# A change to a kernel

A Trainium2 kernel in Tile. Each change is traced through the code before it is run; then its result is given, and at the end why.

## The inputs

From the reference program:

~~~python
D_MODEL = 1024
BATCH = 1
SEQ = 2048
DEPTH = 1
PLE_DIM = 256
MIX_WIDTH = D_MODEL
GDN_WIDTH = MIX_WIDTH // 2
HGRN_WIDTH = MIX_WIDTH - GDN_WIDTH
HEAD_DIM = 128
GDN_HEADS = GDN_WIDTH // HEAD_DIM
HGRN_HEADS = HGRN_WIDTH // HEAD_DIM
CONV_WIDTH = 4
GDN_CHUNK = 64
HGRN_CHUNK = 16
D_FF = 4 * D_MODEL
EPS = 1e-6
OFF_GDN_QKV = 0
OFF_GDN_Z = OFF_GDN_QKV + 3 * GDN_WIDTH
OFF_GDN_A = OFF_GDN_Z + GDN_WIDTH
OFF_GDN_B = OFF_GDN_A + GDN_HEADS
OFF_HG_F = OFF_GDN_B + GDN_HEADS
OFF_HG_I = OFF_HG_F + HGRN_WIDTH
OFF_HG_Q = OFF_HG_I + HGRN_WIDTH
OFF_HG_G = OFF_HG_Q + HGRN_WIDTH
IN_COLS = OFF_HG_G + HGRN_WIDTH
kernel_name = 'hymba_gdn_hgrn2_sandwich_ple'
_drawn_inputs = setup_inputs
def setup_inputs(seed: int = 0) -> dict:
    key = jax.random.key(seed)
    ks = jax.random.split(key, 20)
    f32 = jnp.float32
    nrm = lambda k, shape, scale: scale * jax.random.normal(k, shape, f32)
    gain = lambda k, shape: 1.0 + 0.02 * jax.random.normal(k, shape, f32)
    return {
        'x': jax.random.normal(ks[0], (BATCH, SEQ, D_MODEL), f32),
        'p': jax.random.normal(ks[1], (DEPTH, BATCH, SEQ, PLE_DIM), f32),
        'pre_mix_norm': gain(ks[2], (DEPTH, D_MODEL)),
        'w_in': nrm(ks[3], (DEPTH, D_MODEL, IN_COLS), D_MODEL ** -0.5),
        'gdn_conv': nrm(ks[4], (DEPTH, CONV_WIDTH, 3 * GDN_WIDTH), CONV_WIDTH ** -0.5),
        'gdn_a_log': jnp.log(jax.random.uniform(ks[5], (DEPTH, GDN_HEADS), f32, 1.0, 16.0)),
        'gdn_dt_bias': nrm(ks[6], (DEPTH, GDN_HEADS), 0.1),
        'gdn_norm': gain(ks[7], (DEPTH, HEAD_DIM)),
        'hgrn_lb_logits': nrm(ks[8], (DEPTH, HGRN_WIDTH), 1.0),
        'hgrn_norm': gain(ks[9], (DEPTH, HEAD_DIM)),
        'w_out': nrm(ks[10], (DEPTH, MIX_WIDTH, D_MODEL), MIX_WIDTH ** -0.5),
        'post_mix_norm': gain(ks[11], (DEPTH, D_MODEL)),
        'pre_mlp_norm': gain(ks[12], (DEPTH, D_MODEL)),
        'w_mlp_up': nrm(ks[13], (DEPTH, D_MODEL, D_FF), D_MODEL ** -0.5),
        'w_mlp_down': nrm(ks[14], (DEPTH, D_FF, D_MODEL), D_FF ** -0.5),
        'post_mlp_norm': gain(ks[15], (DEPTH, D_MODEL)),
        'w_ple_proj': nrm(ks[16], (DEPTH, PLE_DIM, D_MODEL), PLE_DIM ** -0.5),
        'ple_norm': gain(ks[17], (DEPTH, D_MODEL)),
        'w_ple_gate': nrm(ks[18], (DEPTH, D_MODEL, D_MODEL), D_MODEL ** -0.5),
    }
def setup_inputs(seed=0):
    import zlib
    import numpy as np
    out = dict(_drawn_inputs(seed))
    spreads = {}
    factors = {'gdn_a_log': 4.188,
     'gdn_dt_bias': 8.0,
     'gdn_norm': 21.2,
     'hgrn_norm': 15.867,
     'post_mix_norm': 10.544,
     'pre_mlp_norm': 14.339,
     'post_mlp_norm': 18.501,
     'ple_norm': 36.394}
    for name, (base, spread) in spreads.items():
        noise = np.random.default_rng([zlib.crc32(name.encode()), seed]).standard_normal(out[name].shape)
        drawn = base * np.exp(spread * noise) if base else spread * noise
        out[name] = __import__('jax').numpy.asarray(drawn.astype(out[name].dtype))
    for name, factor in factors.items():
        out[name] = (out[name] * factor).astype(out[name].dtype)
    return out
~~~

## The kernel

This version passes the check below. Parts that the changes do not touch are left out, as marked.

~~~python
from contextlib import ExitStack
from functools import partial
import numpy as np
import concourse.bass as bass
import concourse.tile as tile
from concourse import mybir
from concourse._compat import with_exitstack
F32 = mybir.dt.float32
F32R = mybir.dt.float32r
BF16 = mybir.dt.bfloat16
U32 = mybir.dt.uint32
AF = mybir.ActivationFunctionType
ALU = mybir.AluOpType
AX = mybir.AxisListType
PSUM = bass.MemoryType.PSUM
DRAM = bass.MemoryType.DRAM
P = 128
T = 2048
D = 1024
KD = D // P
QT = 512
NQ = T // QT
NC = QT // P
FF = 4096
PLE = 256
EPS = 1e-6
LEVELS = (1, 2, 4, 8, 16, 32, 64)
SB = 32
NB = P // SB
GR = P // (NC * NB)
GC = SB // GR
R_PREMIX, R_POSTMIX, R_PREMLP, R_POSTMLP, R_PLE = 0, 8, 16, 24, 32
R_GNORM, R_HNORM, R_LB, R_CONV = 40, 41, 42, 46
N_ROWS = R_CONV + 48
C_IDENT, C_NEG, C_UNIT, C_MASK = 0, 1, 3, 4
N_CONST = C_MASK + len(LEVELS)
OUT_STEPS = (1, 5) + tuple(range(7, 15)) + (15, 25)
MLP_STEPS = (1, 5) + tuple(range(7, 25, 2))
A_STEPS = ((3, 6, 7, 8, 9, 10, 12, 14) + tuple(range(16, 24)) + (24, 26, 28, 30, 32, 34, 36)
           + tuple(range(38, 50)) + (50, 52, 54, 56, 57, 58, 60, 61))
I_STEPS = (22,)
B_STEPS = (24, 26, 28, 30, 32, 34, 36, 38, 40, 42, 43, 44, 45, 46, 48, 50, 52, 53, 54, 56, 57)
A_AHEAD = (-8, -6)
A_LAST = (A_STEPS[:16] + (24, 25, 27, 28, 29, 30, 31) + tuple(range(32, 44))
          + (44, 46, 48, 49, 50, 51, 53, 54))
B_LAST = tuple(range(24, 38)) + (39, 41, 42, 43, 44, 46, 47)
LAST = 44
def constants():
    j = np.arange(P)[:, None]
    i = np.arange(P)[None, :]
    c = np.zeros((P, N_CONST, P), np.float32)
    c[:, C_IDENT] = (i == j)
    c[:, C_NEG] = np.where(j <= i, 0.0, -1e30)
    c[:, C_NEG + 1] = np.where((NB - 1 - j // SB) * SB + j % SB <= i, 0.0, -1e30)
# ... lines 55 to 63 left out
def trunk(ctx, tc, x, xT, pT, vecs, w_in, w_ab, gdn_a_log, gdn_dt_bias, w_out, w_up, w_down,
          w_ple, w_gate, consts, out):
    nc = tc.nc
    V, S, G, PE = nc.vector, nc.scalar, nc.gpsimd, nc.tensor
    cp = ctx.enter_context(tc.tile_pool(name="cp", bufs=1))
    ra = ctx.enter_context(tc.tile_pool(name="ra", bufs=10))
    wctx = ctx.enter_context(ExitStack())
    wp = wctx.enter_context(tc.tile_pool(name="wp", bufs=3, side="right"))
    st = ctx.enter_context(tc.tile_pool(name="st", bufs=2))
    sm = ctx.enter_context(tc.tile_pool(name="sm", bufs=3))
    dr = ctx.enter_context(tc.tile_pool(name="dr", bufs=1, space=DRAM))
    pm = ctx.enter_context(tc.tile_pool(name="pm", bufs=2, space=PSUM))
    pp = ctx.enter_context(tc.tile_pool(name="pp", bufs=4, space=PSUM))
    ph = pp
    po = ctx.enter_context(tc.tile_pool(name="po", bufs=2, space=PSUM))
    def bank(name, pool=None):
        return (pool or pm).tile([P, QT], F32, tag="ps", name=name)
    def blk(c):
        return slice(c * P, (c + 1) * P)
    mixers = ctx.enter_context(ExitStack())
    cm = mixers.enter_context(tc.tile_pool(name="cm", bufs=1))
    cst = cm.tile([P, N_CONST, P], F32, name="cst")
    rows = cp.tile([N_ROWS, P], F32, name="rows")
    dec = cp.tile([4, 2], F32, name="dec")
    ident = cst[:, C_IDENT, :]
    negm = cst[:, C_NEG : C_NEG + 2, :]
    unit = cst[:, C_UNIT, :].rearrange("p (g i) -> p g i", i=SB)
    mask = [cst[:, C_MASK + n, : P if n else P // 2] for n in range(len(LEVELS))]
    cols = cp.tile([P, N_ROWS], F32, name="cols")
    ple_w = cp.tile([P, KD], F32, name="ple_w")
    def col(r):
        return cols[:, r : r + 1]
    lg = cols[:, R_LB : R_LB + 4]
    bounds = cp.tile([P, 5, 4], F32, name="bounds")
    lb, lb1, ha, hna, hb = (bounds[:, i] for i in range(5))
    nexpa = cp.tile([4, 1], F32, name="nexpa")
    def vectors():
        ps = bank("ps_rows", pp)
        PE.transpose(ps[:, :N_ROWS], rows, ident[:N_ROWS, :N_ROWS])
        V.tensor_copy(cols, ps[:, :N_ROWS])
# ... lines 104 to 114 left out
    mhalf = cp.tile([P, NC], F32, name="mhalf")
    V.memset(mhalf, -0.5)
    one = cm.tile([P, P], F32, name="one")
    ones = cp.tile([P, P], F32R, name="ones")
    V.memset(one, 1.0)
    V.tensor_copy(ones, one)
    def rsqrt(v):
        G.tensor_tensor(v, v, mhalf, ALU.pow)
    def split(t, eng, raw):
        S.activation(t[:, 0], raw, AF.Copy)
        eng.tensor_tensor(t[:, 1], raw, t[:, 0], ALU.subtract)
    def weights(name, src, k=KD):
        w = wp.tile([P, 2, k, P], F32R, tag="whl", name=f"w_{name}")
        raw = wp.tile([P, k, P], F32, tag="raw", name=f"raw_{name}", bufs=2)
        nc.sync.dma_start(raw, src)
        split(w, G, raw)
        return w
    cached, sumd = {}, {}
    def keep(key, w):
        c = dr.tile([P, 2 * KD * P], F32, name=f"cache_{key}")
        nc.sync.dma_start(c, w.bitcast(F32).rearrange("p h k n -> p (h k n)"))
        cached[key] = c
    def reload(key, name):
        w = wp.tile([P, 2, KD, P], F32R, tag="whl", name=f"w_{name}")
        nc.sync.dma_start(w.bitcast(F32).rearrange("p h k n -> p (h k n)"), cached[key])
        return w
    def gemm(ps, terms):
        n = len(terms)
        for i, (a, b) in enumerate(terms):
            PE.matmul(ps, a, b, start=i == 0, stop=i == n - 1)
    def project(ps, w, xt):
        terms = []
        for k, xk in enumerate(xt):
            terms += [(w[:, 0, k, :], xk[:, 0, :]), (w[:, 0, k, :], xk[:, 1, :]), (w[:, 1, k, :], xk[:, 0, :])]
        gemm(ps, terms)
    def operand(pool, src, name, scale=None, rsb=None, raw=None, stage=None):
        if raw is None:
            raw = stage.tile([P, QT], F32, tag="ld", name=f"raw_{name}", bufs=2)
            nc.sync.dma_start(raw, src)
        if scale is not None:
            V.scalar_tensor_tensor(raw, raw, scale, rsb, ALU.mult, ALU.mult)
        t = pool.tile([P, 2, QT], F32R, tag="ring", name=name)
        split(t, V, raw)
        return t
    def plain(t):
        return t[:, 1].bitcast(F32)
    def split_in_place(t):
        S.activation(t[:, 0], plain(t), AF.Copy)
        V.tensor_tensor(t[:, 1], plain(t), t[:, 0], ALU.subtract)
    def squares(acc, src, k, name, eng=V):
        if acc is None:
            acc = st.tile([P, QT], F32, tag="acc", name=f"acc_{name}", bufs=3)
            S.activation(acc, src, AF.Square)
        else:
            sq = st.tile([P, QT], F32, tag="sq", name=f"sq_{name}_{k}", bufs=1)
            S.activation(sq, src, AF.Square)
            eng.tensor_tensor(acc, acc, sq, ALU.add)
        return acc
    def spread(m, name):
        rd = dr.tile([1, QT], F32, name=f"rd_{name}")
        nc.sync.dma_start(rd.rearrange("o (p n) -> (o p) n", n=NC), m)
        return rd
    def spread_load(rd, name, pool=None, tag="rsb", bufs=2):
        rsb = (pool or st).tile([P, QT], F32, tag=tag, name=f"rsb_{name}", bufs=bufs)
        nc.sync.dma_start(rsb, rd.broadcast_to([P, QT]))
        return rsb
    def row_norm(acc, scale, eps, name):
        out = []
        for _ in norm_steps(acc, scale, eps, name, out.append):
            pass
        return out[0]
    def tok(q):
        return slice(q * QT, (q + 1) * QT)
    mixd = [[dr.tile([P, QT], F32, name=f"mixd{q}_{k}") for k in range(KD)] for q in range(NQ)]
    h1d = [[dr.tile([P, QT], F32, name=f"h1d{q}_{k}") for k in range(KD)] for q in range(NQ)]
    h2d = [[dr.tile([P, QT], F32, name=f"h2d{q}_{k}") for k in range(KD)] for q in range(NQ)]
    ed = [[dr.tile([P, QT], F32, name=f"ed{q}_{k}") for k in range(KD)] for q in range(NQ)]
    ple_r = [None] * NQ
    def norm_steps(acc, scale, eps, name, done, pool=None):
        hl = st.tile([P, 2, QT], F32R, tag="hl", name=f"hl_{name}", bufs=1)
        split(hl, V, acc)
        yield
        ps = bank(f"nrm_{name}", pool or pp)
        PE.matmul(ps, ones, hl[:, 0, :], start=True, stop=False)
        PE.matmul(ps, ones, hl[:, 1, :], start=False, stop=True)
        row = acc[0:1, :]
        S.activation(row, ps[0:1, :], AF.Copy)
        sd = dr.tile([1, QT], F32, name=f"sd_{name}")
        nc.sync.dma_start(sd, row)
        yield
        m = sm.tile([P, NC], F32, tag="m", name=f"m_{name}")
        nc.sync.dma_start(m, sd.rearrange("o (p n) -> (o p) n", n=NC))
        yield
        V.tensor_scalar(m, m, scale, eps, ALU.mult, ALU.add)
        rsqrt(m)
        yield
        rd = dr.tile([1, QT], F32, name=f"rd_{name}")
        nc.sync.dma_start(rd.rearrange("o (p n) -> (o p) n", n=NC), m)
        done(rd)
    def stage_ple(i, name):
        raw = wp.tile([P, KD, P], F32, tag="raw", name=f"raw_{name}", bufs=2)
        nc.sync.dma_start(raw.rearrange("p (d k) n -> p d k n", k=2),
                          w_ple[4 * i : 4 * i + 4].rearrange("d p k n -> p d k n"))
        def ready(eng):
            w = wp.tile([P, 2, KD, P], F32R, tag="whl", name=f"w_{name}")
            for half in range(2):
                sl = slice(half * KD // 2, (half + 1) * KD // 2)
                split(w[:, :, sl], eng, raw[:, sl])
            return w
        return ready
    def embed_tile(q, d, w, pt, accs, pool, bufs):
        ps = bank(f"mme_{q}_{d}")
        project(ps, w[:, :, 2 * (d % 4) : 2 * (d % 4) + 2], pt)
        e = pool.tile([P, QT], F32, tag="ld", name=f"e{q}_{d}", bufs=bufs)
        S.activation(e, ps, AF.Copy)
        accs[q] = squares(accs[q], ps, d, f"e{q}")
        return lambda: nc.sync.dma_start(ed[q][d], e)
# ... lines 232 to 234 left out
    def next_pool():
        turn[0] += 1
        return ra if (turn[0] - 1) % 28 < 10 else second[0]
    xin = {}
    def mix_operands(q):
        xin[q] = []
        for k in range(KD):
            t = next_pool().tile([P, 2, QT], F32R, tag="ring", name=f"mixT{q}_{k}")
            nc.sync.dma_start(plain(t), mixd[q][k])
            split_in_place(t)
            xin[q].append(t)
            yield
    order = [(q, d) for q in range(NQ) for d in range(KD)]
    staged_out, ready, RAW = {}, {}, 3
    def stage_out(j):
        if j < len(order) and order[j][0] < RAW:
            raw = wp.tile([P, KD, P], F32, tag="raw", name=f"raw_out{j}", bufs=2)
            nc.sync.dma_start(raw, w_out[order[j][1]])
            staged_out[j] = raw
    def ready_out(j):
        if j >= len(order):
            return
        if j not in staged_out:
            ready[j] = reload(f"out{order[j][1]}", f"out{j}")
            return
        ready[j] = wp.tile([P, 2, KD, P], F32R, tag="whl", name=f"w_out{j}")
        split(ready[j], V, staged_out.pop(j))
        if order[j][0] == 0:
            keep(f"out{order[j][1]}", ready[j])
    clock, agenda = [0], {}
    def tick():
        for gen in agenda.pop(clock[0], ()):
            next(gen, None)
        clock[0] += 1
    with ExitStack() as ectx:
        es = ectx.enter_context(tc.tile_pool(name="es", bufs=1))
        with tc.manual_schedule(engines={mybir.EngineType.SP}):
            ple0 = stage_ple(0, "plea0")
            praw = [es.tile([P, 2, QT], F32, name=f"praw{q}") for q in range(2)]
            nc.sync.dma_start(praw[0], pT[:, tok(0)].rearrange("(k p) t -> p k t", p=P))
            rows4 = x[tok(0), :].rearrange("(p c) d -> p c d", c=NC)
            xs = es.tile([P, NC, D], F32, name="xs")
# ... lines 277 to 284 left out
            xraw = es.tile([P, KD, QT], F32, name="xraw")
# ... lines 286 to 291 left out
            ss = sm.tile([P, NC], F32, tag="ss", name="ss_x0")
# ... lines 293 to 297 left out
            for d in range(4):
                stores.append(embed_tile(0, d, ple[0], pts[0], accs, es, 6))
                if d == 1:
                    vectors()
            pts.append([operand(ra, None, f"pT1_{k}", raw=praw[1][:, k]) for k in range(2)])
            ple[1] = ple1(V)
            x_r[0] = spread(ss, "x0")
            rsb = spread_load(x_r[0], "x0")
            for d, q in [(d, 1) for d in range(4)] + [(d, q) for d in range(4, KD) for q in range(2)]:
                stores.append(embed_tile(q, d, ple[d // 4], pts[q], accs, es, 6))
                stores.pop(0)()
                if len(xts[0]) < KD:
                    k = len(xts[0])
                    xts[0].append(operand(ra, None, f"xt0_{k}", col(R_PREMIX + k), rsb, raw=xraw[:, k]))
            for f in stores:
                f()
    with mixers as mctx:
        mp = mctx.enter_context(tc.tile_pool(name="mp", bufs=1))
        m2 = mctx.enter_context(tc.tile_pool(name="m2", bufs=2))
        def flat(t):
            return t.rearrange("p a b -> p (a b)")
        def mt(name, tag, bufs=1, shape=(P, NC, P)):
            return mp.tile(list(shape), F32, tag=tag, name=name, bufs=bufs)
        hist = mp.tile([P, 12, 3], F32, name="hist")
        bound = mp.tile([P, 12, 3], F32, name="bound")
        V.memset(bound, 0.0)
        um = {lev: mp.tile([P, NC // 2, P], F32, name=f"um{lev}") for lev in (5, 6)}
        part = {lev: mp.tile([P, NC // 2, P], F32, name=f"part{lev}") for lev in (5, 6)}
        xt_full = mp.tile([P, NC, P], F32, name="xt_full")
# ... lines 327 to 329 left out
        for h in range(8):
            s0 = mp.tile([P, P], F32, tag=f"S{h}", name=f"S{h}_0", bufs=2)
            V.memset(s0, 0.0)
            state[h] = s0
        def x_scale(q):
            ss2 = sm.tile([P, 2, NC], F32, tag="ss2", name=f"ss2_x{q}")
            rows4 = x[tok(q), :].rearrange("(p c) d -> p c d", c=NC)
            halves, loaded = [(c, a) for c in range(NC) for a in range(2)], []
            for i in range(len(halves) + 1):
                if i < len(halves):
                    c, a = halves[i]
                    t = m2.tile([P, QT], F32, tag="ld", name=f"xs{q}_{c}_{a}", bufs=2)
                    nc.sync.dma_start(t, rows4[:, c, a * QT : (a + 1) * QT])
                    loaded.append(t)
                if i:
                    c, a = halves[i - 1]
                    t = loaded.pop(0)
                    S.activation(t, t, AF.Square, accum_out=ss2[:, a, c : c + 1])
                yield
            ss = sm.tile([P, NC], F32, tag="ss", name=f"ss_x{q}")
# ... lines 350 to 354 left out
        def stage(name, src, k=KD):
            raw = wp.tile([P, k, P], F32, tag="raw", name=f"raw_{name}", bufs=2)
            nc.sync.dma_start(raw, src)
            def ready():
                w = wp.tile([P, 2, k, P], F32R, tag="whl", name=f"w_{name}")
                split(w, V, raw)
                return w
            return ready
        def decays(ps, q):
            gb = mt(f"gb_{q}", "gb", 1, (36, QT))
            sp = m2.tile([4, QT], F32, tag="tmp", name=f"sp_{q}")
            se = m2.tile([4, QT], F32, tag="th", name=f"se_{q}")
            S.activation(sp, ps[0:4, :], AF.Identity, bias=dec[:, 1:2])
            V.memset(gb, 0.0)
            S.activation(gb[32:36, :], ps[32:36, :], AF.Tanh, scale=0.5)
            V.tensor_scalar(gb[32:36, :], gb[32:36, :], 0.5, 0.5, ALU.mult, ALU.add)
            V.scalar_tensor_tensor(se, sp, -1.0, sp, ALU.mult, ALU.max)
            S.activation(se, se, AF.Exp, scale=-1.0)
            S.activation(se, se, AF.Ln, bias=1.0)
            V.scalar_tensor_tensor(sp, sp, 0.0, se, ALU.max, ALU.add)
            V.tensor_scalar(sp, sp, nexpa, None, ALU.mult)
            for c in range(NC):
                V.tensor_tensor_scan(gb[0:4, blk(c)], one[0:4, :], sp[:, blk(c)], 0.0, ALU.mult, ALU.add)
            gd = dr.tile([4, QT], F32, name=f"gd{q}")
            decay[q] = [gd, None]
# ... lines 380 to 383 left out
            V.tensor_copy(back.rearrange("p (n b i) -> p n b i", b=NB, i=SB), odd_back(gb))
            ps = bank(f"ps_gb_{q}", ph)
            for c in range(NC):
                PE.transpose(ps[:, c * 36 : (c + 1) * 36], back[:, blk(c // 2)] if c % 2 else gb[:, blk(c)],
                             ident[:36, :36])
            gcol = sm.tile([P, NC, 36], F32, tag="gcol", name=f"gcol_{q}", bufs=2)
# ... lines 390 to 392 left out
        def boundary():
            w = cols[:, R_CONV : R_CONV + 36].rearrange("p (t j) -> p t j", t=3)
            V.tensor_tensor(bound, hist, w[:, 0, :, None].broadcast_to([P, 12, 3]), ALU.mult)
            for tap, n in ((1, 2), (2, 1)):
                t = sm.tile([P, 12, n], F32, tag="bt", name=f"bt{tap}", bufs=1)
                V.tensor_tensor(t, hist[:, :, tap:], w[:, tap, :, None].broadcast_to([P, 12, n]), ALU.mult)
                V.tensor_tensor(bound[:, :, :n], bound[:, :, :n], t, ALU.add)
        def conv_silu(ps, j, name, tag, bufs, back):
            acc = m2.tile([P, QT], F32, tag="tmp", name=f"acc_{name}")
            S.activation(acc, ps, AF.Copy, scale=col(R_CONV + 36 + j))
            S.activation(hist[:, j, :], ps[:, QT - 3 :], AF.Copy)
            for tap in range(3):
# ... lines 405 to 407 left out
            y = m2.tile([P, QT], F32, tag=tag, name=f"y_{name}", bufs=bufs)
            def last():
                if back:
                    S.activation(even(y), even(acc), AF.Silu)
                    S.activation(odd(y), odd_back(acc), AF.Silu)
                else:
                    S.activation(y, acc, AF.Silu)
            call(clock[0] + 1, last)
            return y
        def by_pair(t):
            return t.rearrange("p (n two) i -> p n two i", two=2)
        def odd_back(t):
            return t.rearrange("p (n two b i) -> p n two b i", two=2, b=NB, i=SB)[:, :, 1, ::-1]
        def odd(t):
            return t.rearrange("p (n two b i) -> p n two b i", two=2, b=NB, i=SB)[:, :, 1]
        def even(t):
            return t.rearrange("p (n two i) -> p n two i", two=2, i=P)[:, :, 0]
        def turned(src, name, pool=None):
            ps = bank(f"t_{name}", pool)
            for c in range(NC):
                PE.transpose(ps[:, blk(c)], src[:, blk(c)], ident)
            return ps
        def gate(ps, name):
            zt = m2.tile([P, QT], F32, tag="zt", name=f"zt_{name}", bufs=4)
            S.activation(zt, ps, AF.Silu)
            return zt
        def finish(q, h, pso, zt, extra, eps, n):
            og = st.tile([P, QT], F32, tag="late", name=f"og_{n}")
            sq = st.tile([P, QT], F32, tag="acc", name=f"osq_{n}", bufs=3)
            S.activation(sq, pso, AF.Square, scale=P ** -0.5)
            V.tensor_tensor(og, pso, zt, ALU.mult)
            if extra is not None:
                V.tensor_tensor(sq, sq, extra, ALU.add)
            rd = []
            yield from norm_steps(sq, 1.0, eps, n, rd.append)
            yield
            rsb = spread_load(rd[0], n)
# ... lines 445 to 449 left out
        def rows_of(g):
            return slice(g * SB, (g + 1) * SB)
        def gdn_mixer(q, h, live):
# ... lines 453 to 459 left out
            cd = sm.tile([P, NC], F32, tag="cd", name=f"cd_{n}")
            tail = sm.tile([P, NC], F32, tag="tail", name=f"tail_{n}")
# ... lines 462 to 472 left out
            ssk = sm.tile([P, NC], F32, tag="ssk", name=f"ssk_{n}")
            rk = sm.tile([P, NC], F32, tag="rk", name=f"rk_{n}")
            both_cc = sm.tile([P, 2, NC], F32, tag="cc", name=f"cc_{n}")
            cc, ncc = both_cc[:, 0], both_cc[:, 1]
            inv = sm.tile([P, NC], F32, tag="inv", name=f"inv_{n}")
            psk = turned(kT, f"k{n}", pp)
            ktail = mt(f"kt_{n}", "ktail", 2)
            for c in range(NC):
                junk = m2.tile([P, P], BF16, tag="jk", name=f"jk_{n}_{c}")
# ... lines 482 to 495 left out
            q2 = m2.tile([P, QT], F32, tag="q2", name=f"q2_{n}")
# ... lines 497 to 519 left out
            ud = dr.tile([NC, NB, SB, SB], F32, name=f"ud_{n}")
# ... lines 521 to 549 left out
            xd = dr.tile([NC, NB, SB, SB], F32, name=f"xd_{n}")
# ... lines 551 to 560 left out
            def pairs(out, lhsT, rhs):
                for p in range(2):
                    PE.matmul(out[:, p], lhsT[:, p], rhs[:, p], start=True, stop=True)
            def two(t):
                return t.rearrange("p (n two) i -> p n (two i)", two=2)
            def pair_bank(name):
                return bank(f"{name}_{n}", pp)[:, : QT // 2].rearrange("p (a i) -> p a i", a=2)
# ... lines 568 to 596 left out
            for c in range(NC):
# ... lines 598 to 600 left out
                r = m2.tile([P, P], F32, tag="r", name=f"r_{n}_{c}", bufs=1)
# ... lines 602 to 605 left out
                w = m2.tile([P, P], F32, tag="w", name=f"w_{n}_{c}")
# ... lines 607 to 610 left out
                s2 = mp.tile([P, P], F32, tag=f"S{h}", name=f"S_{n}_{c}", bufs=2)
# ... lines 612 to 617 left out
        def side(t, n, s, late):
            h = n // 2
            return bass.AP(t.tensor, t.offset + (s if late else 0),
                           [list(t.ap[0]), [h - s if late else h + s, 2], [2 * s, h // (2 * s)], [1, s]])
        def side_of_chunks(t, s, late):
            return bass.AP(t.tensor, t.offset + (s if late else 0),
                           [list(t.ap[0]), [QT // 2 - s if late else QT // 2 + s, 2], [P, 2], [2 * s, P // (2 * s)], [1, s]])
        def fold(dst, src, func, scale=1.0):
            for odd in range(2):
                t = src.rearrange("p (n two t) -> p n two t", two=2, t=P)[:, :, odd]
                S.activation(dst[:, odd * QT // 2 : (odd + 1) * QT // 2].rearrange("p (n t) -> p n t", t=P),
                             t[:, :, ::-1] if odd else t, func, scale=scale)
        def hgrn_mixer(q, h, live):
# ... lines 631 to 639 left out
            def by_half(t, s):
                return t.rearrange("p (a n s) -> p a n s", a=2, s=s)
# ... lines 642 to 650 left out
            for lev, s in enumerate(LEVELS):
# ... lines 652 to 677 left out
                if 2 * s < P:
                    keys = m2.tile([P, QT // 2], F32, tag="keys", name=f"keys_{n}_{lev}")
# ... lines 680 to 694 left out
            for c in range(NC):
# ... lines 696 to 700 left out
                s2 = mp.tile([P, P], F32, tag=f"S{4 + h}", name=f"S_{n}_{c}", bufs=2)
# ... lines 702 to 707 left out
        def to_k(ps, q, h, g, b):
            g["k"] = conv_silu(ps, 4 + h, f"kg{q}_{h}", "kT", 2, True)
        def to_q(ps, q, h, g, b):
            g["q"] = conv_silu(ps, h, f"qg{q}_{h}", "qT", 2, False)
        def to_v(ps, q, h, g, b):
            g["v"] = conv_silu(ps, 8 + h, f"vg{q}_{h}", "vT", 1, True)
        def to_z(ps, q, h, g, b):
            g["z"] = gate(ps, f"zg{q}_{h}")
        def to_f(ps, q, h, g, b):
            n = f"h{q}_{h}"
            th = m2.tile([P, QT], F32, tag="th", name=f"th_{n}")
            fold(th, ps, AF.Tanh, 0.5)
            f = m2.tile([P, QT], F32, tag="f", name=f"f_{n}", bufs=1)
            qk = m2.tile([P, 2, QT], F32, tag="qk", name=f"qk_{n}")
            S.activation(f, th, AF.Identity, scale=ha[:, h : h + 1], bias=hb[:, h : h + 1])
            S.activation(qk[:, 1], th, AF.Identity, scale=hna[:, h : h + 1], bias=ha[:, h : h + 1])
            b["f"], b["qk"] = f, qk
        def to_i(ps, q, h, g, b):
            iT = m2.tile([P, QT], F32, tag="tmp", name=f"iT_h{q}_{h}")
            fold(iT, ps, AF.Copy)
            b["i"] = iT
        def turn_i(q, h, b):
            n = f"h{q}_{h}"
            v = m2.tile([P, NC, P], F32, tag="v", name=f"v_{n}", bufs=2)
            S.activation(flat(v), turned(b.pop("i"), f"i{n}", ph), AF.Copy)
            b["v"] = v
            yield
        def to_hq(ps, q, h, g, b):
            fold(b["qk"][:, 0], ps, AF.Silu)
        def to_hg(ps, q, h, g, b):
            b["z"] = gate(ps, f"gh{q}_{h}")
        KINDS = ((4, to_k), (0, to_q), (8, to_v), (12, to_z), (16, to_f), (20, to_i), (24, to_hq), (28, to_hg))
        decay = {}
        works = []
        def at(t, gen, offsets):
            for o in offsets:
                agenda.setdefault(t + o, []).append(gen)
        def call(t, fn):
            def once():
                fn()
                yield
            at(t, once(), (0,))
        STEPS = SPT = 3
# ... lines 751 to 763 left out
        last = t + LAST
        staged, split_w = {}, {}
        def stage_work(j):
            if j < len(works) and works[j][3] == 0:
                staged[j] = stage(works[j][0], works[j][2])
        def split_work(j):
            if j < len(works):
                split_w[j] = staged.pop(j)() if j in staged else reload(works[j][1], works[j][0])
        def keep_work(j):
            if works[j][3] == 0:
                keep(works[j][1], split_w[j])
        def load_x(q):
            rsb = spread_load(x_r[q], f"x{q}", m2, "rsx", 1)
            raws = {}
            def load(k):
                raws[k] = m2.tile([P, QT], F32, tag="ld", name=f"raw_xt{q}_{k}", bufs=2)
                nc.sync.dma_start(raws[k], xT[blk(k), tok(q)])
            def scale(k):
                V.scalar_tensor_tensor(raws[k], raws[k], col(R_PREMIX + k), rsb, ALU.mult, ALU.mult)
            def ready(k):
                t = ra.tile([P, 2, QT], F32R, tag="ring", name=f"xt{q}_{k}")
                split(t, V, raws.pop(k))
                xts[q].append(t)
# ... lines 787 to 790 left out
            for k in (2, 4):
                t = wp.tile([P, 2, QT], F32, tag="raw", name=f"raw_xt{q}_{k}", bufs=2)
# ... lines 793 to 807 left out
        def down_sums(g):
            a = [wp.tile([P, 2, QT], F32, tag="raw", name=f"wd{g}_{i}", bufs=2) for i in range(2)]
# ... lines 810 to 819 left out
            for i, names in enumerate((("2", "3"), ("4", "1"))):
                c = dr.tile([P, 2 * QT], F32, name=f"sumd{g}_{i}")
# ... lines 822 to 835 left out
        with tc.manual_schedule(engines={mybir.EngineType.SP}):
# ... lines 837 to 872 left out
            def first_outs():
                for j in range(2):
                    ps = held[j] = bank(f"mmo_0_{j}")
                    w = ready.pop(j)
                    for i in range(3 * KD):
                        k, term = i // 3, i % 3
                        PE.matmul(ps, w[:, term // 2, k, :], xin[0][k][:, term % 2, :], start=i == 0, stop=i == 3 * KD - 1)
                        if i % 8 == 7:
                            yield
            outs = first_outs()
            while clock[0] <= last or len(held) < 2 or 1 in ready:
                if fill:
                    q, d = fill.pop(0)
                    new = embed_tile(q, d, ple[d // 4], pts[q], accs, m2, 2)
                    if store:
# ... lines 888 to 900 left out
    ctx.enter_context(tc.tile_pool(name="pad", bufs=1)).tile([P, 48], F32, name="pad")
    second.append(ctx.enter_context(tc.tile_pool(name="rb", bufs=18, reuse_waits="tile")))
    f2 = ctx.enter_context(tc.tile_pool(name="f2", bufs=1, reuse_waits="tile"))
    octx = ctx.enter_context(ExitStack())
    tp = octx.enter_context(tc.tile_pool(name="tp", bufs=2, reuse_waits="tile"))
    beat = [0]
    def later(gen, offsets):
        for o in offsets:
            agenda.setdefault(clock[0] + o, []).append(gen)
    def mm(ps, a, b, start, stop):
        if beat[0] % 8 == 0:
            tick()
        beat[0] += 1
        PE.matmul(ps, a, b, start=start, stop=stop)
    def product(ps, w, xt, start=True, stop=True):
        terms = []
        for wk, xk in zip(w, xt):
            terms += [(wk[0], xk[:, 0, :]), (wk[0], xk[:, 1, :]), (wk[1], xk[:, 0, :])]
        n = len(terms)
        for i, (a, b) in enumerate(terms):
            mm(ps, a, b, start and i == 0, stop and i == n - 1)
    def columns(*tiles):
        return [(t[:, 0, k, :], t[:, 1, k, :]) for t in tiles for k in range(t.shape[2])]
    def ytile(name):
        return f2.tile([P, QT], F32, tag="y", name=name, bufs=16)
    def late(src, name):
        t = st.tile([P, QT], F32, tag="late", name=name)
        nc.sync.dma_start(t, src)
        return t
    h1_r = [None] * NQ
    def rstd_steps(acc, scale, eps, name, done, pool=None, home=None, wait=False):
        hl = st.tile([P, 2, QT], F32R, tag="hl", name=f"hl_{name}", bufs=1)
        split(hl, V, acc)
        yield
        ps = bank(f"nrm_{name}", pool or pp)
        PE.matmul(ps, ones, hl[:, 0, :], start=True, stop=False)
        PE.matmul(ps, ones, hl[:, 1, :], start=False, stop=True)
        r = home() if home else st.tile([P, QT], F32, tag="rsb", name=f"r_{name}", bufs=2)
        t = st.tile([P, QT], F32, tag="sq", name=f"rr_{name}", bufs=1)
        V.tensor_scalar(acc, ps, scale, eps, ALU.mult, ALU.add)
        S.activation(r, acc, AF.Ln)
        S.activation(r, r, AF.Exp, scale=-0.5)
        S.activation(t, r, AF.Square)
        V.tensor_tensor(t, t, acc, ALU.mult)
# ... lines 945 to 949 left out
    def row_of(rows, q):
        def store(r):
            rows[q] = dr.tile([1, QT], F32, name=f"row{len(kept_rows)}")
            kept_rows.append(rows[q])
            nc.sync.dma_start(rows[q], r[0:1, :])
        return store
# ... lines 956 to 975 left out
    def normed(q, ys, acc, skip, gain, dst, name, sums=None, pool=None):
        rd = []
        yield from rstd_steps(acc, 1.0 / D, EPS, f"{name}{q}", rd.append, pool)
        total = yield from residual(q, lambda d: ys[d], rd[0], skip, gain, dst, name, sums)
        if sums is not None:
            yield from rstd_steps(total, 1.0 / D, EPS, f"{sums}{q}", partial(h1_r.__setitem__, q), pool,
                                  lambda: tp.tile([P, QT], F32, tag="rsn", name=f"rn{q}"))
    o_r = {}
    def passed(q):
        rsb = spread_load(o_r[q], f"po{q}")
        def y_of(d):
            y = ytile(f"yp{q}_{d}")
            nc.sync.dma_start(y, yod[q][d])
            return y
        total = yield from residual(q, y_of, rsb, lambda d: xT[blk(d), tok(q)], R_POSTMIX, h1d[q], "p", "h")
        yield from rstd_steps(total, 1.0 / D, EPS, f"h{q}", row_of(h1_r, q), po, wait=True)
    yod = {q: [dr.tile([P, QT], F32, name=f"yod{q}_{d}") for d in range(KD)] for q in (2, 3)}
    def run(gen):
        for _ in gen:
            pass
    tops = {}
    def moving(half, n, k, raw):
        x = next_pool().tile([P, 2, QT], F32R, tag="ring", name=f"t{n}_{half}_{k}")
        split(x, V, raw)
        tops[half][n].append(x)
    def start_operands(half):
        tops[half] = {n: [] for n in ("11", "3", "1", "2", "21", "4", "22")}
    first_b = {}
    def early_operands():
        start_operands(0)
        for k in range(KD // 2):
            for n, kk in (("11", k), ("21", k + KD // 2)):
                b = first_b[kk] = ytile(f"be_{kk}")
                nc.sync.dma_start(b, h1d[0][kk])
                V.scalar_tensor_tensor(b, b, col(R_PREMLP + kk), h1_r[0], ALU.mult, ALU.mult)
                moving(0, n, k, b)
                yield
    def up_operands(half, rsb):
        qs = (2 * half, 2 * half + 1)
        early = half in tops
        if not early:
            start_operands(half)
        for k in range(KD // 2):
            n = f"{half}_{k}"
            b11, b21, b12, b22, t3, t2, t4 = (once(lambda i=i: ytile(f"b{i}_{n}")) for i in range(7))
            if early:
                b11, b21 = (lambda k=k: first_b[k]), (lambda k=k: first_b[k + KD // 2])
            for b, s, kk in ((b12, 1, k), (b22, 1, k + KD // 2), (b11, 0, k), (b21, 0, k + KD // 2)):
                if early and s == 0:
                    continue
                nc.sync.dma_start(b(), h1d[qs[s]][kk])
                V.scalar_tensor_tensor(b(), b(), col(R_PREMLP + kk), rsb[s], ALU.mult, ALU.mult)
            yield
            if not early:
                moving(half, "11", k, b11())
            V.tensor_tensor(t3(), b22(), b12(), ALU.subtract)
            V.tensor_tensor(b12(), b12(), b11(), ALU.subtract)
            yield
            moving(half, "3", k, t3())
            moving(half, "1", k, b12())
            yield
            V.tensor_tensor(t2(), b22(), b12(), ALU.subtract)
            moving(half, "2", k, t2())
            if not early:
                moving(half, "21", k, b21())
            yield
            V.tensor_tensor(t4(), b21(), t2(), ALU.subtract)
            moving(half, "4", k, t4())
            moving(half, "22", k, b22())
            yield
    def once(make):
        kept = []
        def get():
            if not kept:
                kept.append(make())
            return kept[0]
        return get
    prep, x = None, {}
    def u_block(n, t, raw):
        x[n] = t
        split(t.rearrange("p h k n -> p h (k n)"), V, raw)
    def two_blocks(*them):
        w = wp.tile([P, 2, KD, P], F32R, tag="whl", name=f"w_u{them[0][0]}")
        halves = [w[:, :, : KD // 2], w[:, :, KD // 2 :]]
        for t, it in zip(halves, them):
            if it:
                u_block(it[0], t, it[1])
        return halves[1]
    for j, (q, d) in enumerate(order):
# ... lines 1065 to 1072 left out
        if j == len(order) - 5:
            u_raw = [wp.tile([P, 2, QT], F32, tag="raw", name=f"u_raw{i}", bufs=2) for i in range(2)]
            a1, a2 = w_up[0], w_up[FF // P // 2]
            for t, i, src in ((u_raw[0], 0, a1[:, : KD // 2]), (u_raw[1], 1, a1[:, KD // 2 :]),
                              (u_raw[0], 1, a2[:, : KD // 2]), (u_raw[1], 0, a2[:, KD // 2 :])):
                nc.sync.dma_start(t[:, i].rearrange("p (k n) -> p k n", n=P), src)
        if j == len(order) - 2:
            two_blocks(("11", u_raw[0][:, 0]), ("12", u_raw[1][:, 1]))
        if j == len(order) - 1:
            (a11, a21), (s1, s4) = ((t[:, 0], t[:, 1]) for t in u_raw)
            b22 = two_blocks(("22", s1), None)
# ... lines 1084 to 1093 left out
        if j in held:
            ps = held.pop(j)
        else:
            ps = bank(f"mmo_{q}_{d}", pp)
            product(ps, columns(ready.pop(j)), xin[q])
        y = ytile(f"yo{q}_{d}") if q < 2 else tp.tile([P, QT], F32, tag="stg", name=f"yo{q}_{d}")
        S.activation(y, ps, AF.Copy)
        acc = squares(acc, ps, d, f"o{q}")
        ys.append(y)
        if q >= 2:
            nc.sync.dma_start(yod[q][d], y)
        if d == KD - 1 and q < 2:
            later(normed(q, ys, acc, lambda d, q=q: xT[blk(d), tok(q)], R_POSTMIX, h1d[q], "o", "h"), OUT_STEPS)
        elif d == KD - 1:
            later(rstd_steps(acc, 1.0 / D, EPS, f"o{q}", row_of(o_r, q), po, wait=True), OUT_STEPS[:2] + (9,))
# ... lines 1109 to 1112 left out
    u_block("4", wp.tile([P, 2, KD // 2, P], F32R, tag="raw", name="w_u4", bufs=2), s4)
# ... lines 1114 to 1116 left out
    bp = []
    def block(name):
        return bp[0].tile([P, 2, KD // 2, P], F32R, tag="blk", name=name)
    NG = FF // P // 2
    def up_weights(half, g, x):
        n = f"{half}_{g}"
        kh = KD // 2
        a1, a2 = w_up[g], w_up[g + NG]
        a = {}
        for k, src in (("11", a1[:, :kh]), ("21", a2[:, :kh]), ("22", a2[:, kh:]), ("12", a1[:, kh:])):
            a[k] = ytile(f"a{k}_{n}")
            nc.sync.dma_start(a[k].rearrange("p (k n) -> p k n", n=P), src)
        yield
        def to(k, raw):
            x[k] = block(f"wu{k}_{n}")
            split(x[k].rearrange("p h k n -> p h (k n)"), V, raw)
        to("11", a["11"])
        s1 = ytile(f"s1_{n}")
        V.tensor_tensor(s1, a["21"], a["22"], ALU.add)
        V.tensor_tensor(a["21"], a["11"], a["21"], ALU.subtract)
        yield
        to("12", a["12"])
        s2 = ytile(f"s2_{n}")
        V.tensor_tensor(s2, s1, a["11"], ALU.subtract)
        yield
        to("2", s2)
        yield
        to("3", a["21"])
        yield
        to("22", a["22"])
        s4 = ytile(f"s4_{n}")
        V.tensor_tensor(s4, a["12"], s2, ALU.subtract)
        yield
        to("1", s1)
        to("4", s4)
    STRASSEN_DOWN = True
    hidd = {}
    def keep_hidden(half, g, n, t):
        hidd[half, n, g] = dr.tile([P, QT], F32, name=f"hid{n}_{half}_{g}")
        nc.sync.dma_start(hidd[half, n, g], t)
    def down_quadrant(i, j, g):
        return w_down[blk(g + NG * j), i * D // 2 : (i + 1) * D // 2]
    def hidden(half, g, c):
        n = f"{half}_{g}"
        keep_hidden(half, g, "22", c["22"])
        if not STRASSEN_DOWN:
            yield
            keep_hidden(half, g, "12", c["12"])
            return
        t1, t2, t4 = (ytile(f"ht{k}_{n}") for k in (1, 2, 4))
        V.tensor_tensor(t1, c["12"], c["11"], ALU.subtract)
        V.tensor_tensor(c["12"], c["22"], c["12"], ALU.subtract)
# ... lines 1169 to 1174 left out
    def up(half, g, x, between, together=False):
# ... lines 1176 to 1178 left out
        def add(new, old, ps):
            if old != new:
                c[new] = ytile(f"u{new}_{n}")
            V.tensor_tensor(c[new], c[old], ps, ALU.add)
        pools = (pp, pp, pm, po, pp, pp, pm, po)
        seven = (("11", "11"), ("12", "21"), ("2", "2"), ("3", "3"), ("22", "4"), ("1", "1"), ("4", "22"))
        for i, (w, m) in enumerate(seven):
            for gen in between.get(i, ()):
                next(gen, None)
            if i == 2 and stored:
                next(stored.pop(0), None)
            if i in (3, 6):
                k = "11" if i == 3 else "21"
                keep_hidden(half, g, k, c[k])
            if together and i == 2:
                rest = seven[2:]
                sums = [bank(f"u{w}_{n}", pool) for (w, m), pool in zip(rest, pools[2:])]
                for k in range(KD // 2):
                    for ps, (w, m) in zip(sums, rest):
                        product(ps, columns(x[w])[k : k + 1], t[m][k : k + 1], k == 0, k == KD // 2 - 1)
            if together and i >= 2:
                ps = sums[i - 2]
            else:
                ps = bank(f"u{w}_{n}", pools[i])
                product(ps, columns(x[w]), t[m])
            if i == 0:
                c["u"] = ytile(f"u_{n}")
                S.activation(c["u"], ps, AF.Copy)
            elif i == 1:
# ... lines 1208 to 1224 left out
        next(gen)
        stored.append(gen)
    if STRASSEN_DOWN:
        DOWN = (("11", "11"), ("12", "21"), ("2", "2"), ("3", "3"), ("22", "4"), ("1", "1"), ("4", "22"))
    else:
        DOWN = (("11", "11"), ("12", "21"), ("21", "11"), ("22", "21"), ("11", "12"), ("12", "22"), ("21", "12"),
                ("22", "22"))
    ND = len(DOWN) * NG
    LOOK = 3
    ring = {}
    def down_pair(half, j):
        if j >= ND:
            return
        wn, hn = DOWN[j // NG]
        g = j % NG
        a = bp[0].tile([P, 2, QT], F32R, tag="blk", name=f"da_{half}_{j}")
        if len(wn) == 2:
            raw = ytile(f"dr_{half}_{j}")
            nc.sync.dma_start(raw, down_quadrant(int(wn[0]) - 1, int(wn[1]) - 1, g))
        else:
# ... lines 1245 to 1247 left out
        b = bp[0].tile([P, 2, QT], F32R, tag="blk", name=f"db_{half}_{j}")
# ... lines 1249 to 1251 left out
        ring[half, j] = a, b
    def down_pairs(half):
        for j in range(LOOK):
            down_pair(half, j)
            yield
    def down(half, between):
        qs = (2 * half, 2 * half + 1)
        acc = [None, None]
        y = {}
        def close(s, tiles):
            for d, t in enumerate(tiles):
                acc[s] = squares(acc[s], t, f"{len(y)}_{d}", f"y{qs[s]}", G)
        def end(s, pool):
            ys = y["11"] + y["21"] if s == 0 else y["12"] + y["22"]
            later(normed(qs[s], ys, acc[s], lambda d, q=qs[s]: h1d[q][d], R_POSTMLP, h2d[qs[s]], "y", pool=pool),
                  MLP_STEPS)
        def copies(ps, n):
            y[n] = [ytile(f"y{n}_{half}_{d}") for d in range(4)]
            for t, b in zip(y[n], ps):
                S.activation(t, b, AF.Copy)
        def sums(ps, n, m):
            new = y[m] if n == m else [ytile(f"y{n}_{half}_{d}") for d in range(4)]
            for t, u, b in zip(new, y[m], ps):
                V.tensor_tensor(t, u, b, ALU.add)
            y[n] = new
        for i, (wn, hn) in enumerate(DOWN):
            first = STRASSEN_DOWN or i % 2 == 0
            final = STRASSEN_DOWN or i % 2 == 1
            if first:
                odd = (i if STRASSEN_DOWN else i // 2) % 2
                ps = [bank(f"d{half}_{i}_{d}", (pm, pm, po, po)[d] if odd else pp) for d in range(4)]
            for g in range(NG):
                j = i * NG + g
                if j == 2:
                    next(stored.pop(0), None)
                for gen in between.get(ND - j, ()):
                    next(gen, None)
                down_pair(half, j + LOOK)
                a, b = ring.pop((half, j))
                for d in range(4):
                    mm(ps[d], a[:, 0, blk(d)], b[:, 0, :], first and g == 0, False)
                    mm(ps[d], a[:, 0, blk(d)], b[:, 1, :], False, False)
                    mm(ps[d], a[:, 1, blk(d)], b[:, 0, :], False, final and g == NG - 1)
            if STRASSEN_DOWN:
                if i == 0:
# ... lines 1297 to 1304 left out
                elif i == 4:
                    sums(ps, "21", "22")
                    close(0, y["21"])
                    end(0, pp)
                elif i == 5:
                    sums(ps, "22", "22")
# ... lines 1311 to 1323 left out
    def gate_operands(q):
        xin[q] = []
        for k in range(KD):
            t = next_pool().tile([P, 2, QT], F32R, tag="ring", name=f"h2T{q}_{k}")
            nc.sync.dma_start(plain(t), h2d[q][k])
            split_in_place(t)
            xin[q].append(t)
            yield
    gated = {}
    def gate_weights(half, d):
        if d >= KD:
            half, d = half + 1, d - KD
        if half > 1:
            return
        gated[half, d] = []
        for k in range(2):
            raw = ytile(f"rg_{half}_{d}_{k}")
            nc.sync.dma_start(raw.rearrange("p (k n) -> p k n", n=P), w_gate[d][:, k * KD // 2 : (k + 1) * KD // 2])
            t = block(f"wg_{half}_{d}_{k}")
            split(t.rearrange("p h k n -> p h (k n)"), V, raw)
            gated[half, d].append(t)
    def first_gates():
        for d in range(2):
            gate_weights(0, d)
            yield
# ... lines 1349 to 1353 left out
    bp.append(ctx.enter_context(tc.tile_pool(name="bp", bufs=10, side="right", reuse_waits="tile")))
    run(gen)
    x = nxt
    for half in range(2):
        for g in range(NG):
            if half == 0 and g == 0:
                continue
            between = {}
            if g + 1 < NG:
                nxt = {}
                gen = up_weights(half, g + 1, nxt)
                between = {i: [gen] for i in range(7)}
            else:
                pairs = down_pairs(half)
                between = {i: [pairs] for i in (2, 4, 6)}
            if half == 0 and g == 1:
                later(passed(2), list(range(2, 38, 4)) + [40, 46, 50])
            if half == 0 and g == 6:
                later(passed(3), list(range(2, 38, 4)) + [40, 46, 50])
            up(half, g, x, between)
            x = nxt
        if half == 0:
            x, nxt = {}, {}
            gen = up_weights(1, 0, x)
            between = {i: [gen] for i in range(1, 8)}
            ops = up_operands(1, [spread_load(h1_r[q], f"n{q}") for q in (2, 3)])
            for i in range(ND - 4, ND - 67, -3):
                between.setdefault(i, []).append(ops)
        else:
            gen = first_gates()
            between = {i: [gen] for i in (3, 1)}
            ops = [gate_operands(0), gate_operands(1)]
            for n, o in enumerate(ops):
                for i in range(56 - 8 * n, 56 - 8 * n - 9, -1):
                    between.setdefault(i, []).append(o)
        down(half, between)
        for v in between.values():
            for gen in v:
                run(gen)
        assert not stored
    def embedded(q, d, rsb):
        t = bp[0].tile([P, 2, QT], F32, tag="blk", name=f"eg{q}_{d}")
        nc.sync.dma_start(t[:, 0], ed[q][d])
        V.scalar_tensor_tensor(t[:, 0], t[:, 0], ple_w[:, d : d + 1], rsb, ALU.mult, ALU.mult)
        return t
    rsb = {q: spread_load(ple_r[q], f"pg{q}", None, "acc", 3) for q in (0, 1)}
    es, puts = {(q, 0): embedded(q, 0, rsb[q]) for q in (0, 1)}, []
    for half in range(2):
        qs = (2 * half, 2 * half + 1)
        if half == 0:
            later(gate_operands(2), range(8, 24, 2))
            later(gate_operands(3), range(32, 48, 2))
        for d in range(KD):
            w = gated.pop((half, d))
            for a in puts:
                nc.sync.dma_start(*a)
            puts = []
            if d + 1 == KD and half == 0:
                rsb = {q: spread_load(ple_r[q], f"pg{q}", None, "acc", 3) for q in (2, 3)}
            for s, q in enumerate(qs):
                ps = bank(f"mmg_{q}_{d}", pp)
                product(ps, columns(*w), xin[q])
                nq, nd = (q, d + 1) if d + 1 < KD else (q + 2, 0)
                if nq < NQ:
                    es[nq, nd] = embedded(nq, nd, rsb[nq])
                t = es.pop((q, d))
                e, th = t[:, 0], t[:, 1]
                S.activation(th, ps, AF.Tanh, scale=0.5)
                V.scalar_tensor_tensor(th, th, 1.0, e, ALU.add, ALU.mult)
                V.tensor_tensor(th, th, xin[q][d][:, 0, :], ALU.add)
                V.tensor_tensor(th, th, xin[q][d][:, 1, :], ALU.add)
                puts.append((out[blk(d), tok(q)], th))
                if s == 0:
                    gate_weights(half, d + 2)
    for a in puts:
        nc.sync.dma_start(*a)
    while agenda:
        tick()
    assert not agenda
def tiles(w):
    k, n = w.shape
    return w.reshape(k // P, P, n // P, P).transpose(2, 1, 0, 3)
def kernel(x, p, pre_mix_norm, w_in, gdn_conv, gdn_a_log, gdn_dt_bias, gdn_norm, hgrn_lb_logits,
# ... lines 1437 to 1457 left out
    for name, v in given:
        v = np.ascontiguousarray(v)
        arrays[f"in_{name}_dram"] = v
        args.append(nc.dram_tensor(f"in_{name}_dram", v.shape, mybir.dt.from_np(v.dtype),
                                   kind="ExternalInput").ap())
    args.append(nc.dram_tensor("out_0_dram", (D, T), F32, kind="ExternalOutput").ap())
# ... lines 1464 to 1468 left out
~~~

## The check

Each version is built for the chip and then run in the instruction-level simulator with its race detector on. The run must end, and the outputs must be finite and agree with the reference within bounds. A version can fail by a data race, a semaphore race, a deadlock, NaN or inf, wrong values, a read of memory that it has not written, or a refusal by the build. The simulator fills memory that was never written with NaN and refuses most reads of bytes that still belong to an earlier tile. Tile gives a tile its slot at its first write; tiles of one tag take their slots in the order in which the code first writes them, while other ready work may be reordered; a deadlock over slots is found when the kernel is built.

## Change 1, to the kernel above

~~~diff
--- before.py
+++ after.py
@@ -36,6 +36,7 @@
 N_CONST = C_MASK + len(LEVELS)
 OUT_STEPS = (1, 5) + tuple(range(7, 15)) + (15, 25)
 MLP_STEPS = (1, 5) + tuple(range(7, 25, 2))
+AMID_STEPS = (1, 5) + tuple(range(12, 39, 3))
 A_STEPS = ((3, 6, 7, 8, 9, 10, 12, 14) + tuple(range(16, 24)) + (24, 26, 28, 30, 32, 34, 36)
            + tuple(range(38, 50)) + (50, 52, 54, 56, 57, 58, 60, 61))
 I_STEPS = (22,)
@@ -1264,7 +1265,7 @@
         def end(s, pool):
             ys = y["11"] + y["21"] if s == 0 else y["12"] + y["22"]
             later(normed(qs[s], ys, acc[s], lambda d, q=qs[s]: h1d[q][d], R_POSTMLP, h2d[qs[s]], "y", pool=pool),
-                  MLP_STEPS)
+                  MLP_STEPS if s else AMID_STEPS)
         def copies(ps, n):
             y[n] = [ytile(f"y{n}_{half}_{d}") for d in range(4)]
             for t, b in zip(y[n], ps):
@@ -1377,7 +1378,7 @@
             gen = up_weights(1, 0, x)
             between = {i: [gen] for i in range(1, 8)}
             ops = up_operands(1, [spread_load(h1_r[q], f"n{q}") for q in (2, 3)])
-            for i in range(ND - 4, ND - 67, -3):
+            for i in range(ND - 8, ND - 67, -3):
                 between.setdefault(i, []).append(ops)
         else:
             gen = first_gates()
@@ -1396,6 +1397,21 @@
         nc.sync.dma_start(t[:, 0], ed[q][d])
         V.scalar_tensor_tensor(t[:, 0], t[:, 0], ple_w[:, d : d + 1], rsb, ALU.mult, ALU.mult)
         return t
+    def last_tile(q, d, w):
+        t = es.pop((q, d))
+        full = ytile("last")
+        V.tensor_tensor(full, xin[q][d][:, 0, :], xin[q][d][:, 1, :], ALU.add)
+        for a in range(2):
+            sl = slice(a * QT // 2, (a + 1) * QT // 2)
+            ps = bank(f"mmg_{q}_{d}_{a}", pp)[:, : QT // 2]
+            product(ps, columns(*w), [x[:, :, sl] for x in xin[q]])
+            e, th = t[:, 0, sl], t[:, 1, sl]
+            S.activation(th, ps, AF.Tanh, scale=0.5)
+            V.scalar_tensor_tensor(th, th, 1.0, e, ALU.add, ALU.mult)
+            V.tensor_tensor(th, th, full[:, sl], ALU.add)
+            puts.append((out[blk(d), q * QT + a * QT // 2 : q * QT + (a + 1) * QT // 2], th))
+            while len(puts) > 1 - a:
+                nc.sync.dma_start(*puts.pop(0))
     rsb = {q: spread_load(ple_r[q], f"pg{q}", None, "acc", 3) for q in (0, 1)}
     es, puts = {(q, 0): embedded(q, 0, rsb[q]) for q in (0, 1)}, []
     for half in range(2):
@@ -1411,6 +1427,9 @@
             if d + 1 == KD and half == 0:
                 rsb = {q: spread_load(ple_r[q], f"pg{q}", None, "acc", 3) for q in (2, 3)}
             for s, q in enumerate(qs):
+                if (q, d) == (NQ - 1, KD - 1):
+                    last_tile(q, d, w)
+                    continue
                 ps = bank(f"mmg_{q}_{d}", pp)
                 product(ps, columns(*w), xin[q])
                 nq, nd = (q, d + 1) if d + 1 < KD else (q + 2, 0)
~~~

### Trace

1. The diff, hunk by hunk.
 - `AMID_STEPS` is a new tuple `(1, 5) + tuple(range(12, 39, 3))`.
 - `end()` in `down`: `normed` for s=0 is spaced by `AMID_STEPS`; s=1 keeps `MLP_STEPS`. This touches the `y` tag (16 slots), `rsb`, `late`, `hl`, one `pp` bank and `h2d`.
 - The `up_operands(1, ...)` trips start at `ND - 8`, not `ND - 4`. This touches `y` and `ring`.
 - `last_tile` is new: one `y` tile, two `pp` banks, the `blk` tile `es[(3, 7)]`, `puts`, and `out` columns.
 - The gate loop calls `last_tile` for (3, 7) and continues.

2. Step count of `AMID_STEPS`. `range(12, 39, 3)` gives 12, 15, ..., 36, nine values; with 1 and 5 that is 11. `MLP_STEPS` is 2 + `range(7, 25, 2)`, also nine, so 11. The generator gets as many `next` calls as before, so no step of it is lost. Only the spacing differs.

3. Where the steps land. `tick()` runs once per 8 `mm` calls. Each i in `down` has 16 g × 4 d × 3 = 192 calls, 24 ticks. `end(0, pp)` comes after i=4, so 384 calls remain in i=5 and 6. Offset 36 falls at call 288 to 295 after that point, depending on the phase of `beat`. Less 192, that is call 96 to 103 of i=6; at 12 calls per j this is j = 104. The last step therefore runs inside j=104.

4. Do the `y` slots of the delayed q jam a later writer? `ys = y["11"] + y["21"]` keeps eight slots until `residual` has read them. `y["12"]` and `y["22"]` account for the other eight. The next printed `ytile` writers in half 0 are those of `up_weights(1, 0, x)`, hung on `range(1, 8)`, which is ND − j = 7 at j=105. Step 36 is in j=104, before them. In half 1 `first_gates` hangs on 3 and 1, j=109 and 111, also after. The between work of `gate_operands(0)` and `(1)` is at j=56 to 72 and writes `ring`, not `y`.
 Lines 1245-1247 of `down_pair`, the lines of `down` at i=5 and 6, and the body of `residual` are left out. The printed `sums` reuses `y[m]` when n equals m, as in `sums(ps, "22", "22")`. Nothing printed asks for a `y` slot between the end of i=4 and j=105, so the suspicion closes on `between = {i: [gen] for i in range(1, 8)}`, with a margin of less than one j.

5. Do other tags collide while `normed` is stretched? `hl` and the `nrm_` bank are written at offsets 1 and 5, unchanged; at i=5 the products take `(pm, pm, po, po)`, so `pp` has banks once the i=4 sums are read. The `rsb` tag has 2 slots. The two `n{q}` rows loaded for `up_operands` are last read in its load step, which for k=3 is at j=53; the row of q lives in one slot through j=102, and q+1 takes one after i=6. `late` has two slots, used by one `normed` at a time here, as `passed` was placed at g=1 and g=6 of the up phase. These close.

6. Is `h2d[2]` complete before `gate_operands(2)`? In half 1 `normed` for q=2 ends at j=104, while `later(gate_operands(2), range(8, 24, 2))` is registered after `down` returns. For q=3, `MLP_STEPS` ends at 23 and `gate_operands(3)` starts at 32. `h2d[0]` is written in half 0 and read in half 1. Writes precede reads in program order, and Tile orders them.

7. `up_operands` trips. ND = 7 × 16 = 112. `range(104, 45, -3)` gives 104, 101, ..., 47: 20 values, j = 8, 11, ..., 65. For half 1 the generator has 4 k × 5 yields = 20 segments, so all 20 run; the tail `run(gen)` only exhausts it. Formerly there were 21 values and the 20th was at j=61. `tops[1]` is read only in `up(1, 0, ...)`, after `down`.

8. Does the later last segment overfill `y`? The k=3 segments are at j = 53, 56, 59, 62, 65. After j=62, b21, b22 and t2 remain. At i=3 the finished quadrants plus the new one from its sums come to 12 tiles, since three quadrant sets exist before `sums(ps, "21", "22")` makes the fourth (part of these lines is left out, so the count comes from the four printed names). That makes 15. The sixteenth slot serves the raw tile of `down_quadrant` ("22"), freed by its split.
 At j=64 raw 67 takes it; at j=65 `next(gen)` precedes `down_pair(half, j + LOOK)`, so t4 takes it after raw 67's split. t4 reads b21 and t2, which already exist, and then everything of k=3 is released. Raw 68 follows. The first trips, j=8 to 20, find far fewer tiles. No wait points at later work. The `ring` tag has 10 + 18 slots for 7 × 4 operands, and the last readers of `tops[0]` were the up phase. Closed.

9. `last_tile`, names and shapes. `es`, `xin` and `puts` are closure cells that the call reads after they are bound; the `x` of the list comprehension is its own. `es[(3, 7)]` was made at (3, 6) by `embedded(nq, nd, rsb[nq])`. `full` is written over [P, 512] before either half reads it, and its operands are SBUF tiles of `ring`, both starting at partition 0. Each half's `x[:, :, sl]` is [P, 2, 256]; `product` takes `xk[:, 0, :]` as [P, 256], with 8 × 3 = 24 terms into a [P, 256] part of its own bank. The group starts with `start` at i=0, and only `ps` of the same 256 columns is read, so no unwritten PSUM is touched. The Trainium skill's PSUM page limits one matmul output to one bank of 512 fp32; 256 fits.

10. `last_tile`, values. `th` becomes (tanh + 1) × e + (hi + lo), the old sum with the last two adds regrouped, a rounding-sized change. Halves a=0 and a=1 write t columns 0-255 and 256-511, and out columns 1536-1791 and 1792-2047.

11. `puts`. At d=7 the list is flushed and reset, s=0 appends one. a=0 appends a second, `len(puts) > 1` sends the q=2 entry. a=1 appends, `> 0` sends both. The final loop finds none. All columns are stored once. The skipped tail has nothing to do: `nq` is 5, and `gate_weights` is for s=0 only. One `y` slot for "last" is free, since the raw tiles of `gate_weights` end with half 1.

12. Weighing. The riskiest new access is the longer hold of eight `y` slots by the spread `normed`, which ends before the writers at j=105; offset 36 lands at j=104, and the `range(1, 8)` line closes it. The left-out lines of `down`, `down_pair` and `residual` leave a small remainder, a deadlock over `y`. The last tile traces clean. The forecast is that the version passes.

Verdict before the run: it passes the check (chance of passing: 86 in 100).

### Result

The version passed the check. It also gave the right result on a Trainium2 chip.

## Why change 1 passed

A near version deadlocked:

~~~text
DeadlockException: Deadlock detected!
Tile y21_0_1_18622 (needed by I-18626, InstTensorTensor from kernel.py::1276) is waiting for a slot of tag 'y' of pool 'f2' (bufs=16); all of that tag's slots are held by b1_1_3_18110, b3_1_3_18104, b5_1_3_18322, y11_0_0_17508, y11_0_1_17509, y11_0_2_17510, y11_0_3_17511, y21_0_0_18621, y22_0_0_18268, y22_0_1_18269, y22_0_2_18270, y22_0_3_18271, yu_0_0_17123, yu_0_1_17124, yu_0_2_17125, yu_0_3_17126.
[cut]
~~~

From that version to this one:

~~~diff
--- before.py
+++ after.py
@@ -1379,5 +1379,5 @@
             between = {i: [gen] for i in range(1, 8)}
             ops = up_operands(1, [spread_load(h1_r[q], f"n{q}") for q in (2, 3)])
-            for i in range(ND - 12, ND - 67, -3):
+            for i in range(ND - 8, ND - 67, -3):
                 between.setdefault(i, []).append(ops)
         else:
~~~

The tightest place is tag `y`, with `bufs=16`. At the end of i=4, `sums(ps, "21", "22")` makes four new tiles while `y11`, `yu` and `y22` hold twelve, so every operand tile of `up_operands` must be gone by then.

The generator needs 4 × 5 = 20 `next` calls. `range(ND - 8, ND - 67, -3)` gives 20 values, 104 to 47, so the last call is at j=65. There `t4` is made and `b21`, `b22` and `t2` get their last readers. The sums come after j=79.

The near version's `range(ND - 12, ND - 67, -3)` gives 19 values, 100 to 46. The twentieth segment was left to `run(gen)` after `down`, behind the sums in code order. The message shows this: `b1_1_3`, `b3_1_3` and `b5_1_3` are `b21`, `b22` and `t2` of k=3. With the twelve quadrant tiles and `y21_0_0` they make 16, and `y21_0_1` finds no slot.

The rule that decides is that first writes of one tag keep code order and a slot is freed only after its tile's last use, read or write. It comes from the check's statement and the message, with the counts from the code. The near version was refused at build, so nothing of it reached a chip; this version was also right on one.

The trace in hindsight. Steps 7 and 8 decided it: 20 values for 20 segments, and k=3 done at j=65, before the fourth quadrant set. The message confirms step 8's twelve quadrant tiles and its three leftovers.

One false step: 7 says "`tops[1]` is read only in `up(1, 0, ...)`"; the loop calls `up(half, g, x, between)` for all 16 g of half 1, and the operands serve each (likely, as the line binding `t` is left out). They still come after `down`.

Step 12 ranked the `normed` hold riskiest; the near run points to step 8's place. Steps 4, 5 and 8 rested on left-out lines of `down`, `down_pair` and `residual`. The pass settles the step 4 doubt about a deadlock over `y`.

To carry over. When a generator's trips are rescheduled, count the trips against its yields: a segment left for a drain after the loop keeps its tiles' slots, so add those to what the loop's own writers of the same tag need.
